# A change to a kernel

A Trainium2 kernel in raw Bass. Each change is traced through the code before it is run; then its result is given, and at the end why.

## The inputs

From the reference program:

~~~python
D_MODEL = 1024
BATCH = 1
SEQ = 256
DEPTH = 2
MEM_LEN = 256
EPS = 1e-6
SB_HEADS = 8
SB_HEAD_DIM = 64
SB_WIDTH = SB_HEADS * SB_HEAD_DIM
SB_BLOCK = 128
GLA_HEADS = 4
GLA_DK = 64
GLA_DV = 128
GLA_KW = GLA_HEADS * GLA_DK
GLA_VW = GLA_HEADS * GLA_DV
GLA_GATE_RANK = 16
GLA_GATE_TAU = 16.0
GLA_CHUNK = 64
CA_HEADS = 4
CA_HEAD_DIM = 128
CA_WIDTH = CA_HEADS * CA_HEAD_DIM
N_BRANCH = 3
IN_SPLITS = (SB_WIDTH, SB_WIDTH, SB_WIDTH, GLA_KW, GLA_KW, GLA_VW, GLA_GATE_RANK, GLA_VW, CA_WIDTH, N_BRANCH * D_MODEL)
IN_WIDTH = 3 * SB_WIDTH + 2 * GLA_KW + 2 * GLA_VW + GLA_GATE_RANK + CA_WIDTH + N_BRANCH * D_MODEL
D_FF = 2816
N_EXPERTS = 8
TOP_K = 2
D_FF_EXPERT = 3584
N_DENSE = (DEPTH + 1) // 2
N_MOE = DEPTH // 2
kernel_name = 'hybrid_sb_gla_memxattn_moe_trunk'
_drawn_inputs = setup_inputs
def setup_inputs(seed: int = 0) -> dict:
    key = jax.random.key(seed)
    ks = jax.random.split(key, 24)
    f32 = jnp.float32
    L = DEPTH
    def nrm(k, shape, fan_in):
        return jax.random.normal(k, shape, f32) * (fan_in ** -0.5)
    def gain(k, shape):
        return 1.0 + 0.1 * jax.random.normal(k, shape, f32)
    return {
        'x': jax.random.normal(ks[0], (BATCH, SEQ, D_MODEL), f32),
        'mem': jax.random.normal(ks[1], (BATCH, MEM_LEN, D_MODEL), f32),
        'mix_norm_g': gain(ks[2], (L, D_MODEL)),
        'w_in': nrm(ks[3], (L, D_MODEL, IN_WIDTH), D_MODEL),
        'sb_q_g': gain(ks[4], (L, SB_HEAD_DIM)),
        'sb_k_g': gain(ks[5], (L, SB_HEAD_DIM)),
        'gla_a_up': nrm(ks[6], (L, GLA_GATE_RANK, GLA_KW), GLA_GATE_RANK),
        'gla_a_b': 0.1 * jax.random.normal(ks[7], (L, GLA_KW), f32),
        'gla_o_g': gain(ks[8], (L, GLA_DV)),
        'ca_q_g': gain(ks[9], (L, CA_HEAD_DIM)),
        'ca_k_g': gain(ks[10], (L, CA_HEAD_DIM)),
        'mem_norm_g': gain(ks[11], (L, D_MODEL)),
        'w_mem_kv': nrm(ks[12], (L, D_MODEL, 2 * CA_WIDTH), D_MODEL),
        'w_br_sb': nrm(ks[13], (L, SB_WIDTH, D_MODEL), SB_WIDTH),
        'w_br_gla': nrm(ks[14], (L, GLA_VW, D_MODEL), GLA_VW),
        'w_br_ca': nrm(ks[15], (L, CA_WIDTH, D_MODEL), CA_WIDTH),
        'w_out': nrm(ks[16], (L, D_MODEL, D_MODEL), D_MODEL),
        'ffn_norm_g': gain(ks[17], (L, D_MODEL)),
        'ff_w_gate_up': nrm(ks[18], (N_DENSE, D_MODEL, 2 * D_FF), D_MODEL),
        'ff_w_down': nrm(ks[19], (N_DENSE, D_FF, D_MODEL), D_FF),
        'moe_w_router': nrm(ks[20], (N_MOE, D_MODEL, N_EXPERTS), D_MODEL),
        'moe_w_gate_up': nrm(ks[21], (N_MOE, N_EXPERTS, D_MODEL, 2 * D_FF_EXPERT), D_MODEL),
        'moe_w_down': nrm(ks[22], (N_MOE, N_EXPERTS, D_FF_EXPERT, D_MODEL), D_FF_EXPERT),
    }
def setup_inputs(seed=0):
    import zlib
    import numpy as np
    out = dict(_drawn_inputs(seed))
    spreads = {}
    factors = {'ca_q_g': 2.844}
    for name, (base, spread) in spreads.items():
        noise = np.random.default_rng([zlib.crc32(name.encode()), seed]).standard_normal(out[name].shape)
        drawn = base * np.exp(spread * noise) if base else spread * noise
        out[name] = __import__('jax').numpy.asarray(drawn.astype(out[name].dtype))
    for name, factor in factors.items():
        out[name] = (out[name] * factor).astype(out[name].dtype)
    return out
~~~

## The kernel

This version passes the check below. Parts that the changes do not touch are left out, as marked.

~~~python
from contextlib import ExitStack
import concourse.bass as bass
from concourse import mybir
F32 = mybir.dt.float32
F32R = mybir.dt.float32r
I32 = mybir.dt.int32
U32 = mybir.dt.uint32
ALU = mybir.AluOpType
ACT = mybir.ActivationFunctionType
AX = mybir.AxisListType
P = 128
SEQ, DM, MEM = 256, 1024, 256
NT = SEQ // P
KT = DM // P
# ... lines 15 to 21 left out
D_FF, EXPERTS, D_EXP = 2816, 8, 3584
# ... lines 23 to 34 left out
STEPS = D_EXP // BW
HT = BW // P
GU = KT * BW // SLAB
EXP_SLABS = STEPS * (2 * GU + HT)
CAP = P
OVER = 3
SLOTS = EXPERTS + OVER
# ... lines 42 to 54 left out
def product_table(w_in, w_mem_kv, w_br, w_out, ff_gu, ff_down, w_router):
# ... lines 56 to 60 left out
        p.before = [q for q in table if q.banks & banks][-3:]
# ... lines 62 to 77 left out
    def rows(name, layer, w, r, n, lhs, banks):
        slabs = [w[r + P * k:r + P * (k + 1), :] for k in range(n)]
        add(name, layer, "rows", lhs, slabs, DM, banks, "rows")
    for l in range(LAYERS):
# ... lines 82 to 87 left out
        for b in range(BRANCHES):
            for h in range(2):
                cols(f"gate{h}", l, w_in[l], C_GATE + b * DM + h * BW, BW, "xt1", "act")
# ... lines 91 to 102 left out
def trunk(nc, x_in, mem_in, mix_norm_g, w_in, sb_q_g, sb_k_g, gla_a_up, gla_a_b, gla_o_g, ca_q_g,
# ... lines 104 to 111 left out
    result = out[0].rearrange("(t p) d -> p t d", p=P)
    with ExitStack() as ctx:
# ... lines 114 to 120 left out
        xs = sb("xs", [P, NT, DM])
        hn = sb("hn", [P, NT, DM])
        gain = sb("gain", [P, DM])
        gates = sb("gates", [P, NT, DM])
# ... lines 125 to 150 left out
        xt0 = sb("xt0", [P, 2, KT, SEQ], F32R)
# ... lines 152 to 176 left out
        th = xt0[:, :, :, :].rearrange("p s k t -> p (s k t)").rearrange(
            "p (s t d) -> p s t d", s=2, t=NT)
        xg = r1[:, 0:2048].rearrange("p (s k c) -> p s k c", s=2, k=KT)
# ... lines 180 to 208 left out
        ps = ctx.enter_context(nc.psum_tensor("ps", [P, 4 * BW], F32))
        raw_ready = [sem(f"raw_ready{i}") for i in range(RAW)]
        hi_ready, lo_ready, slab_used = sem("hi_ready"), sem("lo_ready"), sem("slab_used")
# ... lines 212 to 235 left out
        r_const, r_hi, r_lo, r_logit, r_assign, r_wd, r_table = (sem(f"route_{n}") for n in (
            "consts", "tokens_hi", "tokens_lo", "logits", "assigned", "weights", "table"))
        sel_ready, gathered, xg_hi, xg_lo, selt_turned, selt_ready = (sem(n) for n in (
            "sel_ready", "gathered", "xg_hi", "xg_lo", "selt_turned", "selt_ready"))
        y_cleared = sem("y_cleared")
        e_silu, e_h, e_turned, e_hi, e_lo, y_hi, y_lo, scattered, added = (sem(n) for n in (
            "e_silu", "e_h", "e_turned", "e_hi", "e_lo", "y_hi", "y_lo", "scattered", "added"))
        stored = sem("stored")
# ... lines 244 to 326 left out
                    take(0)
                take(1)
                edge("end")
        def after_norm(p):
            return p is first_gate or p.name == "router"
        def nth_of(name, l):
            return [p.nth for p in table if p.name == name and p.layer == l][0]
        def acts_before(p):
            return sum(q.taker == "act" for q in table[:table.index(p)])
        def residual(name, l, t):
            q = [q for q in table if q.name == name and q.layer == l][-1]
            return NT * (q.nth - 1) + t + 1
        def head_number(p):
            return [q for q in table if q.name in NORMED].index(p) + 1
        def head_dim(p):
            return SB_DH if p.name in ("sb_q", "sb_k") else CA_DH
        def hidden_tile(p):
            c = [q for q in table if q.name == "ff_up"].index(p)
            part = [x for x in FF_PARTS if FF_BLOCKS[c] in x][0]
            return (FF_BLOCKS[c][0] - part[0][0]) // P
        @block.sync
        def _(sp):
            for t in range(NT):
                sp.dma_start(hn[:, t, :], memory_in[:, t, :]).then_inc(first_tile[t], 16)
            for s, src in enumerate(flat):
                if s == AHEAD - 1:
                    sp.dma_start(xs[:, :, :], tokens).then_inc(x_loaded, 16)
                if s >= RAW:
                    sp.wait_ge(lo_ready, s - RAW + 1)
                dst = raw_slot(s)[:, 0:sizes[s]]
                if len(src.shape) == 3:
                    dst = dst.rearrange("p (k n) -> p k n", k=src.shape[1])
                sp.dma_start(dst, src).then_inc(raw_ready[s % RAW], 16)
            def expert_slabs(e, i):
                gate_up = moe_gate_up[0].rearrange("e (k p) n -> e p k n", p=P)
                j = 0
                def load(src, k):
                    nonlocal j
                    dst, ready, _ = exp_slots[j % EXP_RAW]
                    sp.wait_ge(lo_ready, i * EXP_SLABS + (PRE + j - EXP_RAW + 1))
                    if j == GATES_SLOT:
                        sp.wait_ge(norm_done, NT * (3 * LAYERS))
                    if k > 1:
                        dst = dst.rearrange("p (k n) -> p k n", k=k)
                    sp.dma_start(dst, src).then_inc(ready, 16)
                    j += 1
                def cols(c):
                    n = SLAB // BW
                    for k in range(0, KT, n):
                        load(gate_up[bass.ds(e, 1), :, k:k + n, c:c + BW]
                             .rearrange("e p k n -> p (e k) n"), n)
                def rows(s):
                    for k in range(HT * s, HT * (s + 1)):
                        load(moe_down[0][bass.ds(e, 1), P * k:P * (k + 1), :]
                             .rearrange("e p n -> p (e n)"), 1)
                for s in range(STEPS):
                    cols(BW * s)
                    cols(D_EXP + BW * s)
                    if s > 0:
                        rows(s - 1)
                rows(STEPS - 1)
            sp.wait_ge(merge_step, NT * BRANCHES * LAYERS)
            with sp.Fori(0, EXPERTS) as e:
                expert_slabs(e, e)
            sp.wait_ge(r_table, 1)
            slots = sp.value_load(slot_i[0:1, 0:1], min_val=EXPERTS, max_val=SLOTS)
            with sp.If(slots > EXPERTS) as _:
                with sp.Fori(EXPERTS, slots) as i:
# ... lines 395 to 403 stand in the diff
            def link(ins):
                nonlocal steps
                steps += 1
                ins.then_inc(pool_step, 1)
                pool.wait_ge(pool_step, steps)
            gain_order = [g[l] for l in range(LAYERS) for g in (mem_norm_g, mix_norm_g, ffn_norm_g)]
            def load_gain(k):
                if k > 0:
                    pool.wait_ge(norm_done, NT * k)
                pool.dma_start(gain[:, :], gain_order[k].rearrange("(o d) -> o d", o=1)
                               .broadcast_to([P, DM])).then_inc(gain_loaded, 16)
            def start():
                load_gain(0)
                link(pool.memset(half[:, :], -0.5))
                link(pool.memset(ident[:, :], 0.0))
                pool.affine_select(out=ident[:, :], in_=ident[:, :], compare_op=ALU.not_equal,
                                   fill=1.0, base=0, pattern=[[-1, P]], channel_multiplier=1)\
                    .then_inc(consts, 1)
                pool.wait_ge(consts, 1)
                inverse_root()
                load_gain(1)
            def mixer_constants():
                link(pool.memset(a_up[:, :, :], 0.0))
                for l in range(LAYERS):
                    for i, (g, n) in enumerate(((sb_q_g, SB_DH), (sb_k_g, SB_DH), (gla_o_g, GLA_DV),
                                                (ca_q_g, CA_DH), (ca_k_g, CA_DH))):
                        for r in range(0, P, n):
                            pool.dma_start(head_gains[r:r + n, l, i:i + 1],
                                           g[l].rearrange("(d o) -> d o", o=1),
                                           allow_slow_non_contiguous=True).then_inc(gains_loaded, 16)
                    pool.dma_start(a_up[0:GATE_RANK, l, :], gla_a_up[l]).then_inc(gains_loaded, 16)
                    pool.dma_start(a_up[BIAS:BIAS + 1, l, :], gla_a_b[l]
                                   .rearrange("(o d) -> o d", o=1)).then_inc(gains_loaded, 16)
                link(pool.memset(gaT[:, :], 0.0))
                link(pool.memset(gaT[BIAS:BIAS + 1, :], 1.0))
                link(pool.memset(neg_tri[:, :], -1.0))
                link(pool.memset(neg_one[:, :], -1.0))
                link(pool.memset(cum_tri[:, :], 1.0 / GATE_TAU))
                link(pool.memset(rev_tri[:, :], 1.0 / GATE_TAU))
                link(pool.affine_select(out=neg_tri[:, :], in_=neg_tri[:, :], compare_op=ALU.is_ge,
                                        fill=0.0, base=0, pattern=[[-1, P]], channel_multiplier=1))
                link(pool.affine_select(out=cum_tri[:, :], in_=cum_tri[:, :], compare_op=ALU.is_ge,
                                        fill=0.0, base=0, pattern=[[1, P]], channel_multiplier=-1))
                link(pool.affine_select(out=rev_tri[:, :], in_=rev_tri[:, :], compare_op=ALU.is_gt,
                                        fill=0.0, base=0, pattern=[[-1, P]], channel_multiplier=1))
                link(pool.memset(cum_tri[0:GLA_CHUNK, GLA_CHUNK:P], 0.0))
                pool.memset(rev_tri[GLA_CHUNK:P, 0:GLA_CHUNK], 0.0).then_inc(consts, 1)
                pool.wait_ge(consts, 2)
            norms = 0
            def inverse_root():
                nonlocal norms
                for t in range(NT):
                    norms += 1
                    pool.wait_ge(norm_ms, norms)
                    pool.tensor_tensor(nrstd[:, t:t + 1], nms[:, t:t + 1], half[:, 0:1], ALU.pow)\
                        .then_inc(norm_rs, 1)
                    pool.wait_ge(norm_rs, norms)
            def memory(l):
                inverse_root()
                load_gain(3 * l + 1)
                yield
                yield
            def x_norm(l):
                inverse_root()
                if l == 0:
                    mixer_constants()
                load_gain(3 * l + 2)
# ... lines 471 to 473 left out
            def ffn_norm(l):
                inverse_root()
                if l + 1 < LAYERS:
                    load_gain(3 * l + 3)
                    pool.wait_ge(turn_ready, NT * TURNS * (l + 1))
                    pool.dma_start(hn[:, :, :], memory_in).then_inc(mem_reloaded, 16)
# ... lines 480 to 568 left out
        def _(act):
# ... lines 570 to 598 left out
            def turned(dst, banks, t):
# ... lines 600 to 602 left out
                act.activation(dst[:, 0, :, t * P:(t + 1) * P],
                               banks[:, t * DM:(t + 1) * DM].rearrange("p (k t) -> p k t", k=KT),
                               ACT.Copy).then_inc(turn_hi, 1)
            def start():
                for t in range(NT):
                    act.wait_ge(first_tile[t], 16)
                    square(hn, t)
# ... lines 610 to 612 left out
            def memory(l):
                act.wait_ge(mem_reloaded, 16)
                for t in range(NT):
                    square(hn, t)
# ... lines 617 to 620 left out
            def x_norm(l):
                if l == 0:
                    act.wait_ge(x_loaded, 16)
                for t in range(NT):
                    if l > 0:
                        act.wait_ge(taken["rows"], residual("ff_down", l - 1, t))
                    square(xs, t)
# ... lines 628 to 634 left out
            def edge(p, at):
# ... lines 636 to 639 left out
                elif p.name == "out" and at in ("tile0", "end"):
                    t = int(at == "end")
                    act.wait_ge(taken["rows"], residual("out", p.layer, t))
                    square(xs, t)
# ... lines 644 to 648 left out
            def product(p, side, finish):
# ... lines 650 to 663 left out
                dst, func = {"mem_v": (cv, ACT.Copy), "sb_v": (sv, ACT.Copy),
# ... lines 665 to 667 left out
                             "gate1": (gates[:, :, BW:DM], ACT.Sigmoid),
# ... lines 669 to 798 left out
            for t in range(NT):
                act.activation(th[:, 0, t, :], hn[:, t, :], ACT.Copy).then_inc(r_hi, 1)
            act.wait_ge(r_assign, 1)
            act.activation(wd, wd, ACT.Exp).then_inc(r_wd, 1)
            act.wait_ge(gathered, 1)
            act.activation(xg[:, 0, :, :].rearrange("p k c -> p (k c)"), ps[:, DM:2 * DM], ACT.Copy)\
                .then_inc(xg_hi, 1)
            act.preload_act_table_set("silu_and_others")
            act.wait_ge(r_table, 1)
            slots = act.value_load(slot_i[0:1, 0:1], min_val=EXPERTS, max_val=SLOTS)
            with act.Fori(0, slots) as i:
# ... lines 810 to 825 left out
                act.activation(ysp[:, 0, :], ps[:, 0:DM], ACT.Copy).then_inc(y_hi, 1)
                used = 0
                for s in range(STEPS + 1):
                    if s < STEPS:
# ... lines 830 to 833 left out
                        if s > 0:
                            act.wait_ge(e_h, i * STEPS + s)
# ... lines 836 to 840 left out
                    else:
                        act.wait_ge(e_turned, i * STEPS + s)
                        act.activation(hts[buf[s - 1]][:, 0, :, :].rearrange("p k c -> p (k c)"),
                                       pa[:, 3 * BW:4 * BW], ACT.Copy).then_inc(e_hi, 1)
                    if s < STEPS:
# ... lines 846 to 848 left out
                    if s == STEPS - 1:
                        act.wait_ge(gathered, i * 2 + 3)
                        act.activation(xg[:, 0, :, :].rearrange("p k c -> p (k c)"),
                                       ps[:, DM:2 * DM], ACT.Copy).then_inc(xg_hi, 1)
# ... lines 853 to 856 left out
            act.wait_ge(slab_used, slots * EXP_SLABS + PRE)
            act.activation(ysp[:, 0, :], ps[:, 0:DM], ACT.Copy).then_inc(y_hi, 1)
        @block.vector
        def _(dve):
# ... lines 861 to 867 left out
            def splits_until(n):
                nonlocal done
                while done < min(n, PRE):
                    s, w = done, sizes[done]
                    dve.wait_ge(hi_ready, s + 1)
                    dve.tensor_tensor(w_lo[:, s % SPLIT, 0:w], raw_slot(s)[:, 0:w],
                                      w_hi[:, s % SPLIT, 0:w].bitcast(F32), ALU.subtract)\
# ... lines 875 to 882 left out
            def mean_square(t):
                dve.wait_ge(norm_sq, norms + t + 1)
                dve.tensor_scalar(nms[:, t:t + 1], nms[:, t:t + 1], 1.0 / DM, EPS, ALU.mult,
                                  ALU.add).then_inc(norm_ms, 1)
            def normalise(src, t):
# ... lines 888 to 890 left out
                dve.scalar_tensor_tensor(out=hn[:, t, :], in0=src[:, t, :], scalar=nrstd[:, t:t + 1],
# ... lines 892 to 896 left out
            def turned(dst, banks, t):
# ... lines 898 to 900 left out
                dve.tensor_tensor(
                    dst[:, 1, :, t * P:(t + 1) * P],
                    banks[:, t * DM:(t + 1) * DM].rearrange("p (k t) -> p k t", k=KT),
                    dst[:, 0, :, t * P:(t + 1) * P].bitcast(F32), ALU.subtract)\
# ... lines 905 to 908 left out
            def start():
                for t in range(NT):
                    dve.wait_ge(first_tile[t], 16)
                    mean_square(t)
                    normalise(hn, t)
# ... lines 914 to 916 left out
            def memory(l):
# ... lines 918 to 920 left out
                for t in range(NT):
                    normalise(hn, t)
# ... lines 923 to 926 left out
            def x_norm(l):
# ... lines 928 to 932 left out
                for t in range(NT):
                    normalise(xs, t)
# ... lines 935 to 939 left out
            def ffn_norm(l):
                turned(xt0, ps, 0)
                normalise(xs, 1)
            def edge(p, at):
# ... lines 944 to 949 left out
                elif (p.name, at) == ("out", "two_used"):
                    normalise(xs, 0)
# ... lines 952 to 956 left out
            def take(p, t):
# ... lines 958 to 964 left out
                if p.name in ("out", "ff_down"):
                    dve.tensor_tensor(xs[:, t, :], quad(p)[:, t, :], xs[:, t, :], ALU.add)\
# ... lines 967 to 973 left out
                dst = hn if b == 0 else gates
# ... lines 975 to 979 left out
                else:
                    dve.tensor_tensor(hn[:, t, :], hn[:, t, :], gates[:, t, :], ALU.add)\
# ... lines 982 to 1026 left out
            def head_work(p):
# ... lines 1028 to 1041 left out
                for t in range(NT):
                    ins = dve.tensor_scalar(
                        dst[:, :, t * P:(t + 1) * P],
                        ps[:, DM + t * BW:DM + (t + 1) * BW].rearrange("p (a t) -> p a t", a=4),
# ... lines 1046 to 1053 left out
            def sb_work(l):
                for c in range(SB_HEADS // 2):
# ... lines 1056 to 1073 left out
                    link(dve.tensor_tensor(ot[0][:, 1, c, :], ps[:, 0:SEQ],
                                           ot[0][:, 0, c, :].bitcast(F32), ALU.subtract))
# ... lines 1076 to 1078 left out
            def gla_work(l):
# ... lines 1080 to 1085 left out
                dve.scalar_tensor_tensor(out=la.rearrange("p a b -> p (a b)"), in0=ps[:, 0:BW],
                                         scalar=0.0, in1=lg.rearrange("p a b -> p (a b)"),
                                         op0=ALU.min, op1=ALU.subtract).then_inc(gla_la, 1)
# ... lines 1089 to 1139 left out
                for t in range(NT):
                    cols = slice(t * P, (t + 1) * P)
                    dve.wait_ge(gla_hi, NT * l + t + 1)
                    link(dve.scalar_tensor_tensor(
# ... lines 1144 to 1146 left out
                        op0=ALU.mult, op1=ALU.subtract))
# ... lines 1148 to 1150 left out
            def ca_work(l):
# ... lines 1152 to 1154 left out
                                       ALU.max))
                dve.tensor_scalar(ms[:, 0:n], ms[:, 0:n], -CA_DH ** -0.5, None, ALU.mult)\
                    .then_inc(ca_max, 1)
                yield
                yield
                dve.wait_ge(ca_exp, l + 1)
                dve.sem_inc(side_free, 1)
                link(dve.reciprocal(rstd[:, 0:n], rstd[:, 0:n]))
                yield
                dve.tensor_tensor(probs, probs, rstd[:, 0:n].unsqueeze(2).broadcast_to([P, n, MEM]),
                                  ALU.mult).then_inc(ca_scaled, 1)
                yield
                visit()
                dve.tensor_copy(pT[:, 1, :, :].rearrange("p h t -> p (h t)"), ps[:, 2 * BW:4 * BW])\
                    .then_inc(ca_ptv, 1)
                dve.wait_ge(ca_pt, l + 1)
                dve.wait_ge(ca_ptv, l + 1)
                dve.sem_inc(side_free, 1)
                yield
                yield
                visit()
                dve.wait_ge(ca_hi, l + 1)
                link(dve.tensor_tensor(ot[0][:, 1, :, :].rearrange("p h t -> p (h t)"),
                                       ps[:, 0:2 * BW],
                                       ot[0][:, 0, :, :].rearrange("p h t -> p (h t)").bitcast(F32),
                                       ALU.subtract))
                dve.sem_inc(side_free, 1)
                dve.sem_inc(branch_lo, 1)
                yield
            blocks = 0
            def ff_work(width, k0):
                nonlocal blocks
                blocks += 1
                visit()
                n = width // P
                for t in range(NT):
                    cols = slice(t * P, (t + 1) * P)
                    dve.wait_ge(ff_hi, NT * (blocks - 1) + t + 1)
                    ins = dve.tensor_tensor(
                        ht[:, 1, k0:k0 + n, cols],
                        ps[:, t * BW:t * BW + width].rearrange("p (k t) -> p k t", k=n),
                        ht[:, 0, k0:k0 + n, cols].bitcast(F32), ALU.subtract)
                    ins.then_inc(ff_lo, 1)
                dve.wait_ge(ff_lo, NT * blocks)
                dve.sem_inc(side_free, 1)
                yield
            def side_work(p):
                l = p.layer
                for name in side_names(p):
                    yield name, (head_work(p) if name == "head" else sb_work(l) if name == "sb"
                                 else gla_work(l) if name == "gla" else ca_work(l) if name == "ca"
                                 else ff_work(p.width, hidden_tile(p)))
            in_order(side_work, product, {"start": start, "memory": memory, "x_norm": x_norm,
                                          "x_turn": x_turn, "ffn_tokens": ffn_norm})
            dve.wait_ge(r_const, 1)
            for t in range(NT):
                link(dve.max(top[:, t, :], logit[:, t, :]))
                link(dve.max_index(topu[:, t, :], top[:, t, :], logit[:, t, :]))
            link(dve.tensor_copy(topi, topu[:, :, :]))
            every = iota_e.unsqueeze(1).broadcast_to([P, NT, E])
            link(dve.tensor_tensor(pick1, every, topi[:, :, 0:1].broadcast_to([P, NT, E]),
                                   ALU.is_equal))
            link(dve.tensor_tensor(pick2, every, topi[:, :, 1:2].broadcast_to([P, NT, E]),
                                   ALU.is_equal))
            link(dve.tensor_tensor(wd.unsqueeze(2), top[:, :, 1:2], top[:, :, 0:1], ALU.subtract))
            dve.tensor_tensor(assign, pick1, pick2, ALU.add).then_inc(r_assign, 1)
            link(dve.memset(slot_pos, -1.0))
# ... lines 1222 to 1231 stand in the diff
                                          .rearrange("p (t e) -> p t e", t=NT), scalar=1.0,
                                          in1=assign, op0=ALU.add, op1=ALU.mult))
            link(dve.tensor_scalar(pos, pos, 1.0, None, ALU.subtract))
# ... lines 1235 to 1240 stand in the diff
            three = [P, OVER, E]
            link(dve.tensor_tensor(mk, oidx.unsqueeze(1).broadcast_to(three),
                                   order.unsqueeze(2).broadcast_to(three), ALU.is_equal))
            link(dve.tensor_tensor(mk, mk, over.unsqueeze(1).broadcast_to(three), ALU.mult))
# ... lines 1245 to 1253 stand in the diff
            link(dve.tensor_tensor(w2, w1, wd, ALU.mult))
            link(dve.tensor_tensor(pick1, pick1, w1.unsqueeze(2).broadcast_to([P, NT, E]), ALU.mult))
            link(dve.tensor_tensor(pick2, pick2, w2.unsqueeze(2).broadcast_to([P, NT, E]), ALU.mult))
            comb = slot_comb[:, :, 1:1 + E]
            link(dve.tensor_tensor(comb, pick1, pick2, ALU.add))
            for t in range(NT):
                link(dve.tensor_tensor(mtmp, mk, pos[:, t:t + 1, :].broadcast_to(three), ALU.mult))
                link(dve.tensor_reduce(slot_pos[:, t, E:SLOTS], mtmp, AX.X, ALU.add))
                link(dve.tensor_scalar(slot_pos[:, t, E:SLOTS], slot_pos[:, t, E:SLOTS], float(CAP),
                                       None, ALU.subtract))
# ... lines 1264 to 1269 stand in the diff
                dve.wait_ge(y_hi, n)
                dve.tensor_tensor(ysp[:, 1, :], ps[:, 0:DM], ysp[:, 0, :].bitcast(F32),
                                  ALU.subtract).then_inc(y_lo, 1)
            def add_slot(i):
                dve.wait_ge(scattered, i + 1)
                for t in range(NT):
                    q = (1 - t) * DM
                    dve.scalar_tensor_tensor(out=xs[:, t, :], in0=ps[:, q:q + DM],
                                             scalar=slot_comb[:, t, bass.ds(i, 1)],
                                             in1=xs[:, t, :], op0=ALU.mult, op1=ALU.add)\
                        .then_inc(added, 1)
            with dve.Fori(0, slots) as i:
                at = i * EXP_SLABS
                j = 0
                def expert_split(n):
                    nonlocal j
                    while j < min(n, EXP_SLABS):
                        s = PRE + j
                        dve.wait_ge(hi_ready, at + (s + 1))
                        dve.tensor_tensor(w_lo[:, s % SPLIT, :], exp_slots[j % EXP_RAW][0],
                                          w_hi[:, s % SPLIT, :].bitcast(F32), ALU.subtract)\
                            .then_inc(lo_ready, 1)
                        j += 1
                expert_split(AHEAD)
                output_lo(i + 1)
                used = 0
                for s in range(STEPS + 1):
                    if s < STEPS:
                        for _ in range(GU):
                            used += 1
                            expert_split(used + AHEAD)
                    if s > 0:
                        dve.wait_ge(e_hi, i * STEPS + s)
                        v = hts[buf[s - 1]][:, :, :, :].rearrange("p s k c -> p s (k c)")
                        dve.tensor_tensor(v[:, 1, :], pa[:, 3 * BW:4 * BW],
                                          v[:, 0, :].bitcast(F32), ALU.subtract).then_inc(e_lo, 1)
                    else:
                        add_slot(i)
                    if s < STEPS:
                        for _ in range(GU):
                            used += 1
                            expert_split(used + AHEAD)
                        dve.wait_ge(slab_used, at + (PRE + used))
                        dve.wait_ge(e_silu, i * STEPS + (s + 1))
                        if s > 0:
                            dve.wait_ge(e_turned, i * STEPS + s)
                        dve.tensor_tensor(hb, pa[:, BW:2 * BW], hs, ALU.mult).then_inc(e_h, 1)
                    if s == 1:
                        dve.wait_ge(selt_turned, i + 1)
                        for t in range(NT):
                            dve.tensor_scalar(sel[:, t, :], iota_c[:, :],
                                              slot_pos[:, t, bass.ds(i + 1, 1)], None,
                                              ALU.is_equal).then_inc(sel_ready, 1)
                    if s > 0:
                        for _ in range(HT):
                            used += 1
                            expert_split(used + AHEAD)
                    if s == STEPS - 1:
                        dve.wait_ge(gathered, i * 2 + 4)
                        dve.tensor_copy(xg[:, 1, :, :].rearrange("p k c -> p (k c)"),
                                        ps[:, DM:2 * DM]).then_inc(xg_lo, 1)
            output_lo(slots + 1)
            add_slot(slots)
        @block.tensor
        def _(pe):
            frees = 0
            def enter():
                nonlocal frees
                if frees:
                    pe.wait_ge(side_free, frees)
                frees += 1
            lhs_of = {"xt0": xt0, "xt1": xt1, "ot0": ot[0], "ot1": ot[1], "ht": ht}
            norms = turns = ffs = 0
            def turn_tokens(normed, banks, t):
                nonlocal norms, turns
                if banks is ps and t == 0:
                    enter()
                if normed:
                    norms += 1
                    pe.wait_ge(norm_done, norms)
                for k in range(KT):
                    ins = pe.transpose(banks[:, t * DM + k * P:t * DM + (k + 1) * P],
                                       hn[:, t, k * P:(k + 1) * P], ident[:, :])
                ins.then_inc(turn_ready, 1)
                turns += 1
            def start():
                pe.wait_ge(consts, 1)
                for t in range(NT):
                    turn_tokens(True, pa, t)
            def memory(l):
                yield
                last_up = [q for q in table if q.name == "ff_up"][-1]
                pe.wait_ge(taken["dve"], last_up.nth)
                for t in range(NT):
                    turn_tokens(True, pa, t)
                yield
            def x_norm(l):
                pass
            def x_turn(l):
                yield
                for t in range(NT):
                    turn_tokens(True, ps, t)
                yield
            def ffn_norm(l):
                turn_tokens(True, ps, 0)
            def merged_turn(l, t):
                pe.wait_ge(merge_step, NT * (BRANCHES * (l + 1) - 1) + t + 1)
                turn_tokens(False, ps, t)
            def passes(dst, hi, lo, m_hi, m_lo, first, last):
                pe.matmul(dst, hi, m_hi, start=first, stop=False)
                pe.matmul(dst, hi, m_lo, start=False, stop=False)
                return pe.matmul(dst, lo, m_hi, start=False, stop=last)
            def product(p, side, finish):
                if p.name == "ff_down":
                    enter()
                    pe.wait_ge(ff_lo, ffs * NT)
                if p.name.startswith("branch"):
                    pe.wait_ge(branch_lo, BRANCHES * p.layer + int(p.name[-1]) + 1)
                lhs = lhs_of[p.lhs]
                b = min(p.banks)
                kts = len(p.slabs) * max(1, SLAB // p.width) if p.width >= 256 else KT
                per = kts // len(p.slabs)
                def ready(tiles):
                    if p.kind == "cols":
                        banks = {b + t for t in tiles}
                    else:
                        banks = {b + 2 * t + c for t in tiles for c in range(2)}
                    for q in p.before:
                        both = q.banks & banks
                        if both and q.kind == "cols":
                            pe.wait_ge(taken[q.taker], q.nth)
# ... lines 1401 to 1405 left out
                def multiply(n, tiles):
                    s = p.first + n
                    pe.wait_ge(lo_ready, s + 1)
                    for kk in range(per):
                        k = n * per + kk
                        for t in tiles:
                            hi, lo = (lhs[:, h, k, t * P:(t + 1) * P] for h in range(2))
                            for c in range(0, p.width, BW):
# ... lines 1414 to 1417 left out
                                else:
                                    dst = (pa if b == 0 else ps)[:, t * DM + c:t * DM + c + w]
# ... lines 1420 to 1451 left out
            def head_work():
# ... lines 1453 to 1456 left out
                for t in range(NT):
                    headed += 1
                    pe.wait_ge(head_scaled, headed)
                    for a in range(4):
                        ins = pe.transpose(ps[:, DM + t * BW + a * P:DM + t * BW + (a + 1) * P],
# ... lines 1462 to 1593 left out
                ins.then_inc(side_ready, 1)
                yield
                yield
                yield
                yield
                enter()
                pe.wait_ge(ca_scaled, l + 1)
                for m in range(NT):
                    for t in range(NT):
                        for h in range(CA_HEADS):
                            at = m * 2 * BW + h * SEQ + t * P
                            ins = pe.transpose(ps[:, at:at + P],
                                               probs[:, t * CA_HEADS + h, m * P:(m + 1) * P],
                                               ident[:, :])
                ins.then_inc(side_ready, 1)
                yield
                yield
                enter()
                pe.wait_ge(ca_pt, l + 1)
                pe.wait_ge(ca_ptv, l + 1)
                for h in range(CA_HEADS):
                    for m in range(NT):
                        ins = mm(ps[:, h * SEQ:(h + 1) * SEQ], cv[:, m, h * CA_DH:(h + 1) * CA_DH],
                                 pT[:, m, h, :], h % 2 == 0 and m == 0, m == NT - 1)
                ins.then_inc(side_ready, 1)
                yield
            def ff_work(width):
                nonlocal ffs
                ffs += 1
                enter()
                pe.wait_ge(ff_h, ffs)
                for t in range(NT):
                    for a in range(width // P):
                        ins = pe.transpose(ps[:, t * BW + a * P:t * BW + (a + 1) * P],
                                           sq[:, t, a * P:(a + 1) * P], ident[:, :])
                ins.then_inc(side_ready, 1)
                yield
            def side_work(p):
                l = p.layer
                for name in side_names(p):
                    yield name, (head_work() if name == "head" else sb_work(l) if name == "sb"
                                 else gla_work(l) if name == "gla" else ca_work(l) if name == "ca"
                                 else ff_work(p.width))
            in_order(side_work, product, {"start": start, "memory": memory, "x_norm": x_norm,
                                          "x_turn": x_turn, "ffn_tokens": ffn_norm})
            enter()
            pe.wait_ge(r_assign, 1)
            mm(ps[:, 0:E], utri[:, :], assign[:, 0, :], True, True)
            mm(ps[:, E:2 * E], ones[:, :], assign[:, 0, :], False, False)
            mm(ps[:, E:2 * E], utri[:, :], assign[:, 1, :], False, True)
            mm(ps[:, 2 * E:3 * E], ones[:, :], assign[:, 0, :], False, False)
            mm(ps[:, 2 * E:3 * E], ones[:, :], assign[:, 1, :], False, True).then_inc(side_ready, 1)
            def gather(n, h):
                pe.wait_ge(sel_ready, n * NT + NT)
                for k in range(KT):
                    for t in range(NT):
                        ins = mm(ps[:, DM + k * P:DM + (k + 1) * P],
                                 th[:, h, t, k * P:(k + 1) * P], sel[:, t, :],
                                 k % 4 == 0 and t == 0, t == NT - 1)
                ins.then_inc(gathered, 1)
            def scatter(n):
                pe.wait_ge(selt_ready, n + 1)
                pe.wait_ge(y_lo, n + 1)
                for t in range(NT):
                    for c in range(2):
                        for h in range(2):
                            dst = (1 - t) * DM + c * BW
# ... lines 1661 to 1669 stand in the diff
            slots = pe.value_load(slot_i[0:1, 0:1], min_val=EXPERTS, max_val=SLOTS)
            with pe.Fori(0, slots) as i:
                at = i * EXP_SLABS
                j = 0
                def block_of(bank):
                    nonlocal j
                    n = SLAB // BW
                    for q in range(GU):
                        s = PRE + j
                        pe.wait_ge(lo_ready, at + (s + 1))
                        for kk in range(n):
                            k = q * n + kk
                            cols = slice(kk * BW, (kk + 1) * BW)
                            ins = passes(pa[:, bank * BW:(bank + 1) * BW], xg[:, 0, k, :],
                                         xg[:, 1, k, :], w_hi[:, s % SPLIT, cols],
                                         w_lo[:, s % SPLIT, cols], k == 0, k == KT - 1)
                        ins.then_inc(slab_used, 1)
                        j += 1
                def down(s):
                    nonlocal j
                    pe.wait_ge(e_lo, i * STEPS + (s + 1))
                    for k in range(HT):
                        q = PRE + j
                        pe.wait_ge(lo_ready, at + (q + 1))
                        for c in range(0, DM, BW):
                            ins = passes(ps[:, c:c + BW], hts[buf[s]][:, 0, k, :],
                                         hts[buf[s]][:, 1, k, :], w_hi[:, q % SPLIT, c:c + BW],
                                         w_lo[:, q % SPLIT, c:c + BW], s == 0 and k == 0,
                                         s == STEPS - 1 and k == HT - 1)
                        ins.then_inc(slab_used, 1)
                        j += 1
                for s in range(STEPS + 1):
                    if s == 0:
                        pe.wait_ge(xg_hi, i + 1)
                        pe.wait_ge(xg_lo, i + 1)
                    if s < STEPS:
                        if s > 0:
                            pe.wait_ge(e_silu, i * STEPS + s)
                        block_of(0)
                    if s == 0:
                        scatter(i)
                        for t in range(NT):
                            ins = pe.transpose(pa[:, 2 * BW + t * P:2 * BW + (t + 1) * P],
                                               sel[:, t, :].bitcast(F32), ident[:, :])
                        ins.then_inc(selt_turned, 1)
                    else:
                        pe.wait_ge(e_h, i * STEPS + s)
                        if s > 1:
                            pe.wait_ge(e_lo, i * STEPS + (s - 1))
                        for a in range(HT):
                            ins = pe.transpose(pa[:, 3 * BW + a * P:3 * BW + (a + 1) * P],
                                               hb[:, a * P:(a + 1) * P], ident[:, :])
                        ins.then_inc(e_turned, 1)
                    if s < STEPS:
                        block_of(1)
                    if s == 1:
                        pe.wait_ge(added, i * NT + NT)
                    if s == STEPS - 1:
                        gather(i + 1, 0)
                    if s > 0:
                        down(s - 1)
                    if s == STEPS - 1:
                        pe.wait_ge(xg_hi, i + 2)
                        gather(i + 1, 1)
            scatter(slots)
_INS = ["x", "mem", "mix_norm_g", "w_in", "sb_q_g", "sb_k_g", "gla_a_up", "gla_a_b", "gla_o_g",
        "ca_q_g", "ca_k_g", "mem_norm_g", "w_mem_kv", "w_br_sb", "w_br_gla", "w_br_ca", "w_out",
        "ffn_norm_g", "ff_w_gate_up", "ff_w_down", "moe_w_router", "moe_w_gate_up", "moe_w_down"]
def kernel(**inputs):
    import numpy as np
    from concourse import bacc
    from concourse.bass_utils import run_bass_kernel_spmd
    nc = bacc.Bacc("TRN2", target_bir_lowering=False, num_devices=1)
    arrays, args = {}, []
    for name in _INS:
        a = np.ascontiguousarray(inputs[name])
        arrays[f"in_{name}"] = a
        args.append(nc.dram_tensor(f"in_{name}", a.shape, mybir.dt.from_np(a.dtype),
                                   kind="ExternalInput").ap())
    out = nc.dram_tensor("out", [1, SEQ, DM], F32, kind="ExternalOutput").ap()
    trunk(nc, *args, out)
    return run_bass_kernel_spmd(nc, [arrays], core_ids=[0]).results[0]["out"]
~~~

## The check

Each version is built for the chip and then run in the instruction-level simulator with its race detector on. The run must end, and the outputs must be finite and agree with the reference within bounds. A version can fail by a data race, a semaphore race, a deadlock, NaN or inf, wrong values, a read of memory that it has not written, or a refusal by the build. The simulator fills memory that was never written with NaN and refuses most reads of bytes that still belong to an earlier tile.

## Change 1, to the kernel above

~~~diff
--- before.py
+++ after.py
@@ -395,9 +395,10 @@
                     e = sp.value_load(slot_i[0:1, bass.ds(i - (EXPERTS - 1), 1)], min_val=0,
                                       max_val=EXPERTS - 1)
                     expert_slabs(e, i)
-            sp.wait_ge(added, slots * NT + NT)
-            sp.dma_start(result, xs[:, :, :]).then_inc(stored, 16)
-            sp.wait_ge(stored, 16)
+            for t in range(NT):
+                sp.wait_ge(added, slots * NT + (t + 1))
+                sp.dma_start(result[:, t, :], xs[:, t, :]).then_inc(stored, 16)
+            sp.wait_ge(stored, NT * 16)
         @block.gpsimd
         def _(pool):
             steps = 0
@@ -1222,10 +1223,6 @@
             link(dve.memset(slot_comb, 0.0))
             link(dve.memset(ozero, 0.0))
             dve.memset(selT.bitcast(F32), 0.0).then_inc(selt_ready, 1)
-            for t in range(NT):
-                dve.wait_ge(r_hi, t + 1)
-                dve.tensor_tensor(th[:, 1, t, :], hn[:, t, :], th[:, 0, t, :].bitcast(F32),
-                                  ALU.subtract).then_inc(r_lo, 1)
             visit()
             pos = slot_pos[:, :, 0:E]
             link(dve.scalar_tensor_tensor(out=pos, in0=ps[:, 0:NT * E]
@@ -1235,6 +1232,10 @@
             for t in range(NT):
                 dve.tensor_scalar(sel[:, t, :], iota_c[:, :], slot_pos[:, t, 0:1], None,
                                   ALU.is_equal).then_inc(sel_ready, 1)
+            for t in range(NT):
+                dve.wait_ge(r_hi, t + 1)
+                dve.tensor_tensor(th[:, 1, t, :], hn[:, t, :], th[:, 0, t, :].bitcast(F32),
+                                  ALU.subtract).then_inc(r_lo, 1)
             link(dve.tensor_scalar(over, ps[:, NT * E:(NT + 1) * E], float(CAP), None, ALU.is_gt))
             link(dve.tensor_tensor_scan(oidx, over, ozero, 0.0, ALU.add, ALU.add))
             link(dve.tensor_scalar(slotf[:, 0:1], oidx[:, E - 1:E], float(E), None, ALU.add))
@@ -1245,9 +1246,6 @@
             link(dve.tensor_tensor(mtmp, mk, iota_e.unsqueeze(1).broadcast_to(three), ALU.mult))
             link(dve.tensor_reduce(slotf[:, 1:1 + OVER], mtmp, AX.X, ALU.add))
             dve.tensor_copy(slot_i[0:1, :], slotf[0:1, :]).then_inc(r_table, 1)
-            dve.wait_ge(gathered, 2)
-            dve.tensor_copy(xg[:, 1, :, :].rearrange("p k c -> p (k c)"), ps[:, DM:2 * DM])\
-                .then_inc(xg_lo, 1)
             dve.wait_ge(r_wd, 1)
             link(dve.tensor_scalar(w1, wd, 1.0, None, ALU.add))
             link(dve.reciprocal(w1, w1))
@@ -1264,6 +1262,9 @@
                 link(dve.tensor_tensor(mtmp, mk, comb[:, t:t + 1, :].broadcast_to(three), ALU.mult))
                 link(dve.tensor_reduce(slot_comb[:, t, 1 + E:1 + SLOTS], mtmp, AX.X, ALU.add))
             dve.memset(ps[:, 0:DM], 0.0).then_inc(y_cleared, 1)
+            dve.wait_ge(gathered, 2)
+            dve.tensor_copy(xg[:, 1, :, :].rearrange("p k c -> p (k c)"), ps[:, DM:2 * DM])\
+                .then_inc(xg_lo, 1)
             dve.wait_ge(r_table, 1)
             slots = dve.value_load(slot_i[0:1, 0:1], min_val=EXPERTS, max_val=SLOTS)
             def output_lo(n):
@@ -1661,9 +1662,9 @@
                             ins = mm(ps[:, dst:dst + BW], selT[:, t * P:(t + 1) * P],
                                      ysp[:, h, c * BW:(c + 1) * BW], h == 0, h == 1)
                 ins.then_inc(scattered, 1)
-            pe.wait_ge(r_lo, NT)
             gather(0, 0)
             pe.wait_ge(xg_hi, 1)
+            pe.wait_ge(r_lo, NT)
             gather(0, 1)
             pe.wait_ge(xg_lo, 1)
             pe.wait_ge(r_table, 1)
~~~

### Trace

1. Inventory.
- SP tail: one wait and one store of `xs` become a loop of NT=2 waits and stores. It touches `added`, `stored`, `xs` and `result`.
- DVE: the loop waiting `r_hi`, writing `th[:, 1, t, :]` and incrementing `r_lo` moves from before `visit()` to after the two `sel` writes.
- DVE: the `gathered` >= 2 wait and the copy to `xg[:, 1]` move from after `r_table` to after `y_cleared`.
- PE: `wait_ge(r_lo, NT)` moves from before `gather(0, 0)` to before `gather(0, 1)`.

2. SP store counts. `add_slot(i)` runs for i=0..slots-1 in the loop and once more as `add_slot(slots)`, each giving NT=2 increments of `added`. With slots=8, the loop ends at 16, and the final call gives 17 after tile 0 and 18 after tile 1. The new waits are 16+1 and 16+2. Each store therefore follows the last write of its own tile. Tile 1's final add touches `xs[:, 1, :]` while the first store reads `xs[:, 0, :]`, so the bytes are disjoint.

3. Can the shared `stored` semaphore pass early? Two DMAs add 16 each, and the only wait is for 32, the whole total. The Trainium skill's page on DMA warns about intermediate values with two DMAs in flight; here none is waited on. `result[:, t, :]` is [128, 1024], matching `xs[:, t, :]`. This closes at `sp.wait_ge(stored, NT * 16)`.

4. Low halves of the tokens. DVE writes `th[:, 1, 0]` and `th[:, 1, 1]`, taking `r_lo` to 2. The only printed gather that reads h=1 at the start is `gather(0, 1)`, now directly behind `pe.wait_ge(r_lo, NT)`. That side is closed. The later gathers come after it in PE program order.

5. High halves of the tokens. ACT writes them:
`act.activation(th[:, 0, t, :], hn[:, t, :], ACT.Copy).then_inc(r_hi, 1)`.
PE reads them in `gather(0, 0)` through `th[:, h, t, k * P:(k + 1) * P]` with h=0. What orders the two? Formerly PE waited `r_lo` >= 2, and each `r_lo` increment came from a DVE instruction behind `dve.wait_ge(r_hi, t + 1)`. The chain was ACT write, `r_hi`, DVE, `r_lo`, PE. Now `gather(0, 0)` has only `pe.wait_ge(sel_ready, n * NT + NT)`, which is 2 for n=0.

6. Does `sel_ready` carry the ACT writes transitively? The DVE order is now: `r_const` wait, top values, `r_assign`, memsets, `visit()`, `pos`, two `sel` writes raising `sel_ready` to 2, and only then the `r_hi` waits. `visit()` pairs with PE's count matmuls, which wait `r_assign` and an earlier `side_free`. Those matmuls read `utri`, `ones` and `assign`, not ACT's new output. On ACT, the next signals after the copies are `r_wd` and then `xg_hi`. DVE waits `r_wd` after the `sel` writes, and PE waits `xg_hi` only after `gather(0, 0)`. No printed edge runs from either `r_hi` increment to PE's first gather.

7. Could another route close it? ACT reaches `act.wait_ge(r_assign, 1)` after issuing the copies, but that wait orders ACT behind DVE, not the reverse. The bodies of `mm` and `visit`, and Pool's producer of `r_const`, are left out; no printed line gives them an `r_hi` wait. The Trainium skill's architecture overview states that engines run in parallel and synchronise only through semaphores, so the long DVE routing sequence orders nothing. `th` is a view of `xt0`, whose old contents are the previous operand, so an early read is of initialised stale bytes. The suspicion stands: ACT's write and PE's read of `th[:, 0]` are unordered.

8. The delayed `xg[:, 1]` copy. PE issues `gather(0, 1)` once `xg_hi` is 1 and `r_lo` is 2. DVE reaches `gathered` >= 2 after routing work needing `r_wd`, which ACT issues before it waits `gathered`. PE then needs `xg_lo`, supplied by this copy, and `r_table`, already issued. No cycle appears in the printed waits. The copy still precedes the DVE slot loop, so `xg_lo` reaches 1 before the first expert product.

9. PSUM overlap made possible by that move. `dve.memset(ps[:, 0:DM], 0.0)` may now overlap gather 0 or 1. The memset covers the first two banks of `ps`, and the gathers write `DM:2*DM`, the last two. The count columns in the first bank were read earlier by the same DVE stream, for `pos` and `over`. There is no bank collision here.

10. Could the moved `th[:, 1]` subtraction find `hn` overwritten by `sel` or `pos`? `slot_pos` was already memset before the old subtraction. The declaration of `sel` is left out, so that alias cannot be judged.

11. Forecast: the stores and the delayed copy hold. The fault met first is in `gather(0, 0)`, whose read of ACT's `th[:, 0]` lost its transitive ordering when the `r_lo` wait moved. A race detector should report it even where timing happens to favour ACT; stale values are the secondary consequence.

Verdict before the run: it fails with a data race (chance of passing: 6 in 100).

### Result

The version failed with a data race.

~~~text
RaceCondition: Single-core race (core 0)
READ(xt0) without proper synchronization with prior op WRITE(xt0) which is Activation instruction #452, but this READ is only synchronized with Activation instructions through #451.
Prior Instruction I-3228 : ACT Activation wait:S[slab_used]>=229 out=[dt.float32r@xt0_set:[[4096, 128], [1, 1024]]] in=[dt.float32@hn_set:[[2048, 128], [1, 1024]], 0, 1, 0] func=ActivationFunctionType.Copy  update:S[route_tokens_hi]++1
Current Instruction I-9565 :  PE Matmult wait:S[sel_ready]>=2 out=[dt.float32@ps_set+1024:[[2048, 128], [1, 128]]] in=[dt.float32r@r1_set+7168:[[8192, 128], [1, 128]], dt.float32r@xt0_set:[[4096, 128], [1, 128]]] start_tensor_calc=True stop_tensor_calc=False tile_size=(128, 128) tile_position=(0, 0) 
~~~

## Trying a fix

Steps 5 to 7 found this fault. Prior I-3228 is the Activation copy, #452, writing `th[:, 0, 0, :]` in `xt0` and raising `route_tokens_hi`; current I-9565 is the first matmul of `gather(0, 0)`, waiting only for `sel_ready` >= 2. PE needs both `r_hi` increments before that gather.

~~~diff
--- before.py
+++ after.py
@@ -1663,4 +1663,5 @@
                                      ysp[:, h, c * BW:(c + 1) * BW], h == 0, h == 1)
                 ins.then_inc(scattered, 1)
+            pe.wait_ge(r_hi, NT)
             gather(0, 0)
             pe.wait_ge(xg_hi, 1)
~~~

ACT raises `r_hi` once per tile, so PE's wait for NT covers both copies before `gather(0, 0)`, while `r_lo` still guards `gather(0, 1)`. The copies precede ACT's own `r_assign` wait and need nothing from these gathers, so no cycle appears. No later `r_hi` increment is printed. The remaining risk is a second fault in the moved `xg[:, 1]` copy or in the two stores; their printed waits and byte ranges hold, which leaves that risk small. Chance of passing: 93 in 100.

The patched version passed the check.

The pass confirms that the direct wait on `r_hi` closes the race with the split store and all three moves kept; the patched version was not run on a chip. This cures the fault and gives up no part of the change. The first matmul of `gather(0, 0)` reads only the first copy, so the wait for NT also orders it after the second copy, which it does not need. A `dve.wait_ge(r_hi, NT)` before the `sel` writes would also serve, but it would put the `sel` writes behind both copies, which they do not need.

## Why change 1 failed

The rule is the one in the Trainium skill's architecture overview: engines run in parallel, ordered only by semaphores, and unsynchronised access to the same memory is a real hazard. Before the change, PE's `r_lo` wait ahead of `gather(0, 0)` protected these lines, since each increment came from a DVE subtraction behind an `r_hi` wait. A chip is exposed as well: if ACT lags, PE multiplies the old contents of `xt0`.

The trace in hindsight. The forecast was right. Steps 5 and 6 decided it and hold. Recounted: the final `added` waits are 17 and 18 for 8 slots, `stored` totals 32, and `gather` writes only columns 1024 to 2047 of `ps` while the memset covers 0 to 1023.

Step 7 rested on the left-out bodies of `mm` and `visit` and guessed that Pool produces `r_const`. The message settles what mattered there: no edge covers ACT's first copy. Step 10 left the place of `sel` open; the message shows the matmul's other operand, `sel`, in `r1_set+7168`, not in `hn_set`. For `pos`, the remark in step 10 is the answer: `pos` is a view of `slot_pos`, which the passing version before the change had already cleared ahead of the subtraction. Steps 2, 3, 8 and 9 concern lines that the patched version leaves in place, and it passed.

To carry over. When a wait is moved past its first consumer, or its producer past another signal, list every write the wait carried, directly or through other engines (here ACT's `th[:, 0]` behind `r_lo`), and find for each reader left ahead of it another chain of waits that covers those writes.
